# A change to a kernel

A Trainium2 kernel in raw Bass for eight cores. Each change is traced through the code before it is run; then its result is given, and at the end why.

## The inputs

From the reference program:

~~~python
D_MODEL = 1024
BATCH = 32
SEQ = 2048
DEPTH = 1
HEAD_DIM = 64
N_HEADS = D_MODEL // HEAD_DIM
N_HEADS_NA = N_HEADS // 2
N_HEADS_DIL = N_HEADS - N_HEADS_NA
GRID_W = 64
NA_ROWS_MAX = 8
NA_COLS = 16
DIL_PAIRS = ((128, 1), (512, 4), (2048, 16))
ROPE_THETA = 10000.0
N_GROUPS = 4
EXPERTS_PER_GROUP = 8
N_EXPERTS = N_GROUPS * EXPERTS_PER_GROUP
TOP_K_IN_GROUP = 2
D_EXPERT = 512
PLE_DIM = 256
EPS = 1e-6
NEG = -1e30
kernel_name = "hybrid_na_dilated_hiermoe_encoder"
def setup_inputs(seed: int = 0) -> dict:
    key = jax.random.key(seed)
    ks = jax.random.split(key, 23)
    f32 = jnp.float32
    D = D_MODEL
    na_w = N_HEADS_NA * HEAD_DIM
    dil_w = N_HEADS_DIL * HEAD_DIM
    def nrm(k, shape, sc):
        return sc * jax.random.normal(k, shape, f32)
    def gain(k, shape):
        return 1.0 + 0.05 * jax.random.normal(k, shape, f32)
    return {
        "x": nrm(ks[0], (BATCH, SEQ, D), 1.0),
        "p": nrm(ks[1], (DEPTH, BATCH, SEQ, PLE_DIM), 1.0),
        "g_attn": gain(ks[2], (DEPTH, D)),
        "w_qkv": nrm(ks[3], (DEPTH, D, 3 * D), D ** -0.5),
        "q_norm_na": gain(ks[4], (DEPTH, HEAD_DIM)),
        "k_norm_na": gain(ks[5], (DEPTH, HEAD_DIM)),
        "rpb_na": nrm(ks[6], (DEPTH, N_HEADS_NA, 2 * NA_ROWS_MAX - 1, 2 * NA_COLS - 1), 0.5),
        "q_norm_dil": gain(ks[7], (DEPTH, HEAD_DIM)),
        "k_norm_dil": gain(ks[8], (DEPTH, HEAD_DIM)),
        "g_out_na": gain(ks[9], (DEPTH, na_w)),
        "g_out_dil": gain(ks[10], (DEPTH, dil_w)),
        "w_o": nrm(ks[11], (DEPTH, D, D), D ** -0.5),
        "g_ffn": gain(ks[12], (DEPTH, D)),
        "w_router_group": nrm(ks[13], (DEPTH, D, N_GROUPS), D ** -0.5),
        "b_router_group": nrm(ks[14], (DEPTH, N_GROUPS), 0.01),
        "w_router_expert": nrm(ks[15], (DEPTH, N_GROUPS, D, EXPERTS_PER_GROUP), D ** -0.5),
        "b_router_expert": nrm(ks[16], (DEPTH, N_GROUPS, EXPERTS_PER_GROUP), 0.01),
        "w_exp_gate": nrm(ks[17], (DEPTH, N_EXPERTS, D, D_EXPERT), D ** -0.5),
        "w_exp_up": nrm(ks[18], (DEPTH, N_EXPERTS, D, D_EXPERT), D ** -0.5),
        "w_exp_down": nrm(ks[19], (DEPTH, N_EXPERTS, D_EXPERT, D), D_EXPERT ** -0.5),
        "g_ple": gain(ks[20], (DEPTH, D)),
        "w_ple_gate": nrm(ks[21], (DEPTH, D, D), D ** -0.5),
        "w_ple_proj": nrm(ks[22], (DEPTH, PLE_DIM, D), PLE_DIM ** -0.5),
    }
~~~

## The kernel

This version passes the check below. Parts that the changes do not touch are left out, as marked.

~~~python
import contextlib
import heapq
import numpy as np
import concourse.bass as bass
import concourse.mybir as mybir
from concourse.bass_utils import run_bass_kernel_spmd
F32 = mybir.dt.float32
BF16 = mybir.dt.bfloat16
U8 = mybir.dt.uint8
I32 = mybir.dt.int32
ALU = mybir.AluOpType
AF = mybir.ActivationFunctionType
AX = mybir.AxisListType
S = 2048
D = 1024
NCH = 16
NCORES = 8
EPS = 1e-6
SEM_EPOCH = 12000
class Buf:
    __slots__ = ("name", "last_w", "readers", "excl")
    def __init__(self, name="", excl=False):
        self.name = name
        self.last_w = None
        self.readers = []
        self.excl = excl
class Inst:
    __slots__ = ("eng", "fn", "deps", "is_dma", "dsem", "need_inc", "sem", "val", "odeps", "cost")
    def __init__(self, eng, fn, is_dma, dsem):
        self.eng = eng
        self.fn = fn
        self.deps = []
        self.is_dma = is_dma
        self.dsem = dsem
        self.need_inc = False
        self.sem = None
        self.val = None
        self.odeps = []
        self.cost = None
class DmaSem:
    def __init__(self, name, group=False, free=False):
        self.name = name
        self.free = free
        self.group = group
        self.count = 0
        self.handle = None
class Prog:
    ENGS = ("pe", "act", "dve", "pool", "sp")
    def __init__(self, nc):
        self.nc = nc
        self.E = {"pe": nc.tensor, "act": nc.scalar, "dve": nc.vector, "pool": nc.gpsimd, "sp": nc.sync}
        self.insts = []
        self.dsems = []
        self.last = {}
        self.dmas_since = []
        self.bar_deps = []
        self.bar_pending = set()
    def dma_sem(self, name, group=False, free=False):
        s = DmaSem(name, group, free)
        self.dsems.append(s)
        return s
    def barrier(self):
        carry = list(self.bar_deps) if self.bar_pending else []
        self.bar_deps = list(self.last.values()) + list(self.dmas_since) + carry
        self.bar_pending = set(self.ENGS)
        self.dmas_since = []
    def op(self, eng, fn, reads=(), writes=(), dsem=None, indep=False, extra=()):
        ins = Inst(eng, fn, dsem is not None, dsem)
        deps = {}
        xr = [b for b in reads if b.excl]
# ... lines 71 to 76 left out
        for b in reads_d:
            if b.last_w is not None:
                deps[id(b.last_w)] = b.last_w
        for b in writes_d:
            if b.last_w is not None:
                deps[id(b.last_w)] = b.last_w
            for r in b.readers:
                deps[id(r)] = r
        if eng in self.bar_pending:
            self.bar_pending.discard(eng)
            for d in self.bar_deps:
                if d.is_dma or d.eng != eng:
                    deps[id(d)] = d
        for d in extra:
            deps[id(d)] = d
        for d in deps.values():
            if d is ins:
                continue
            ins.odeps.append(d)
            if d.eng == "pe" and eng == "pe" and not d.is_dma and dsem is None:
                continue
            ins.deps.append(d)
            d.need_inc = True
        for b in reads:
            b.readers.append(ins)
        for b in writes:
            b.last_w = ins
            b.readers = []
        self.insts.append(ins)
        if ins.is_dma:
            if not dsem.free:
                self.dmas_since.append(ins)
        else:
            self.last[eng] = ins
        return ins
    def reorder(self, i0):
        seg = self.insts[i0:]
        n = len(seg)
        pos = {id(x): i for i, x in enumerate(seg)}
        succ = [[] for _ in range(n)]
        npred = [0] * n
        first, lastd = {}, {}
        for i, x in enumerate(seg):
            pre = {pos[id(d)] for d in x.odeps if id(d) in pos}
            if x.eng in first:
                pre.add(first[x.eng])
            else:
                first[x.eng] = i
            if x.is_dma:
                if id(x.dsem) in lastd:
                    pre.add(lastd[id(x.dsem)])
                lastd[id(x.dsem)] = i
            for p in pre:
                succ[p].append(i)
            npred[i] = len(pre)
        base = {"pe": (0.25, 0.0), "act": (0.4, 0.0), "dve": (0.4, 0.0), "pool": (0.4, 0.0), "sp": (0.35, 0.0)}
        free = {k: 0.0 for k in self.ENGS}
        fut = {k: [] for k in self.ENGS}
        rdy = {k: [] for k in self.ENGS}
        avail = [0.0] * n
        for i in range(n):
            if npred[i] == 0:
                heapq.heappush(fut[seg[i].eng], (0.0, i))
        out = []
        while len(out) < n:
            best = None
            for k in self.ENGS:
                t = free[k]
                while fut[k] and fut[k][0][0] <= t:
                    heapq.heappush(rdy[k], heapq.heappop(fut[k])[1])
                if rdy[k]:
                    s = t
                elif fut[k]:
                    s = fut[k][0][0]
                else:
                    continue
                if best is None or s < best[0]:
                    best = (s, k)
            s, k = best
            while fut[k] and fut[k][0][0] <= s:
                heapq.heappush(rdy[k], heapq.heappop(fut[k])[1])
            i = heapq.heappop(rdy[k])
            x = seg[i]
            if x.is_dma:
                c = 0.35 if k == "sp" else 1.0
                done = s + c + (x.cost or 4.0)
            else:
                c = x.cost or base[k][0]
                done = s + c
            free[k] = s + c
            out.append((s, i))
            for j in succ[i]:
                y = seg[j]
                r = done + (0.06 if y.eng == k and not x.is_dma else 0.22)
                if y.eng == k and not x.is_dma and k == "pe":
                    r = done
                if avail[j] < r:
                    avail[j] = r
                npred[j] -= 1
                if npred[j] == 0:
                    heapq.heappush(fut[y.eng], (avail[j], j))
        self.est = max(free.values())
        self.insts[i0:] = [seg[i] for _, i in out]
        for x in self.insts[i0:]:
            if not x.is_dma:
                self.last[x.eng] = x
    def emit(self, stack, final_wait=()):
        nc = self.nc
        ecount = {k: 0 for k in self.E}
        eepoch = {k: 0 for k in self.E}
        for ins in self.insts:
            if ins.is_dma:
                ins.dsem.count += 16
                ins.sem = ins.dsem
                ins.val = ins.dsem.count
            elif ins.need_inc:
                if ecount[ins.eng] >= SEM_EPOCH:
                    ecount[ins.eng] = 0
                    eepoch[ins.eng] += 1
# ... lines 196 to 199 left out
        for k in self.E:
            for ep in range(eepoch[k] + 1):
                handles[(k, ep)] = stack.enter_context(nc.semaphore(f"s_{k}_{ep}"))
        for s in self.dsems:
            s.handle = stack.enter_context(nc.semaphore(f"d_{s.name}"))
        self.nsem = len(handles) + len(self.dsems)
        waited = {k: {} for k in self.E}
        nwait = 0
        for ins in self.insts:
            e = self.E[ins.eng]
            need = {}
            for d in ins.deps:
                key = d.sem
                val = d.sem.count if (d.is_dma and d.sem.group) else d.val
                if need.get(key, 0) < val:
                    need[key] = val
            w = waited[ins.eng]
            for key, val in need.items():
                if w.get(key, 0) >= val:
                    continue
                w[key] = val
# ... lines 221 to 223 left out
            bi = ins.fn(e)
            if ins.is_dma:
                bi.then_inc(ins.dsem.handle, 16)
            elif ins.need_inc:
                bi.then_inc(handles[ins.sem], 1)
# ... lines 229 to 231 left out
class Arena:
    def __init__(self, nc, stack, nbytes):
        self.t = stack.enter_context(nc.sbuf_tensor("arena", [128, nbytes], U8))
        self.n = nbytes
        self.top = 0
        self.peak = 0
    def alloc(self, shape, dtype):
        isz = 2 if dtype == BF16 else 4
        n = int(np.prod(shape))
        size = (n * isz + 63) // 64 * 64
        off = self.top
        self.last_off = off
        self.top += size
        self.peak = max(self.peak, self.top)
        assert self.top <= self.n, f"SBUF arena overflow {self.top} > {self.n}"
        ap = self.t[:, off:off + n * isz].bitcast(dtype)
        if len(shape) == 2:
            ap = ap.rearrange("p (a b) -> p a b", a=shape[0])
        elif len(shape) == 3:
            ap = ap.rearrange("p (a b c) -> p a b c", a=shape[0], b=shape[1])
        return ap
def _rope_tables():
    half = 32
    inv = np.float32(10000.0) ** (-(np.arange(half, dtype=np.float32) / np.float32(half)))
    ang = np.arange(S, dtype=np.float32)[:, None] * inv[None, :].astype(np.float32)
    return np.cos(ang).astype(np.float32), np.sin(ang).astype(np.float32)
def _na_structure():
# ... lines 259 to 266 left out
    for dl in range(-3, 4):
        tiles.append(np.tile(colm, (2, 2)).astype(np.float32))
        tdelta.append(dl + 3)
    lists = []
    for qc in range(16):
        lst = []
        for kc in range(16):
            dl = kc - qc
            vm = np.zeros((128, 128), bool)
            for kr in range(2):
                for qr in range(2):
                    r2 = 2 * kc + kr
                    r = 2 * qc + qr
                    if row_start[r] <= r2 < row_start[r] + 8:
                        vm[kr * 64:(kr + 1) * 64, qr * 64:(qr + 1) * 64] = colm
            if not vm.any():
                continue
            assert abs(dl) <= 3
# ... lines 285 to 297 left out
def _na_bias_gather_index():
    p = np.arange(128)
    f = np.arange(128)
    kr = (p // 64)[:, None, None]
    kcol = (p % 64)[:, None, None]
    qr = (f // 64)[None, None, :]
    c = (f % 64)[None, None, :]
    dl = (np.arange(7) - 3)[None, :, None]
    ri = np.clip(2 * dl + kr - qr + 7, 0, 14) + 0 * c
    ci = np.clip(kcol - c + 15, 0, 30) + 0 * dl
    return ri.astype(np.int64), ci.astype(np.int64)
_NA_TILES, _NA_TDELTA, _NA_LISTS = _na_structure()
NT_NA = _NA_TILES.shape[1]
def _runs(ids):
    out = []
    s = 0
    for i in range(1, len(ids) + 1):
        if i == len(ids) or ids[i] != ids[i - 1] + 1:
            out.append((s, i - s))
            s = i
    return out
NE_X = 32
NT_MAX = 256
NWB = 5
QEND = 0.88
def build_program(nseq=4):
    nc = bass.Bass("TRN2", target_bir_lowering=False)
    def din(name, shape):
        return nc.dram_tensor(name, list(shape), F32, kind="ExternalInput").ap()
# ... lines 327 to 332 left out
    biasG = din("biasG", [8, 128, 7 * 128])
# ... lines 334 to 351 left out
    out = nc.dram_tensor("out", [nseq, S, D], F32, kind="ExternalOutput").ap()
    NTOK = nseq * S
    NCK = NTOK // 128
    CAP = NTOK
    RPE = CAP // 128
    NT = 2 * NTOK // 128 + NE_X
    dXM = nc.dram_tensor("dXM", [NTOK, D], F32).ap()
    dH = nc.dram_tensor("dH", [NTOK, D], BF16).ap()
    dPerm = nc.dram_tensor("dPerm", [NE_X * CAP, 2], I32).ap()
    dW = [nc.dram_tensor(f"dW{i}", [NE_X, 128, 2048], BF16).ap() for i in range(6)]
    dY = nc.dram_tensor("dY", [NT * 128, D], F32).ap()
    dHT = nc.dram_tensor("dHT", [NCH, 128, D], BF16).ap()
    dV = nc.dram_tensor("dV", [NCH, 128, 384], BF16).ap()
    dWq = nc.dram_tensor("dWq", [4, 128, 6144], BF16).ap()
    dWo = nc.dram_tensor("dWo", [2, 128, 4096], BF16).ap()
    dEB = nc.dram_tensor("dEB", [8, 128, NT_NA * 128], BF16).ap()
    dRp = nc.dram_tensor("dRp", [NCH, 128, 256], F32).ap()
    dTbl = nc.dram_tensor("dTbl", [2 * 128, 4], I32).ap()
    P = Prog(nc)
    stack = contextlib.ExitStack()
    ARN = 212736
    ar = Arena(nc, stack, ARN)
    AR0 = nc.sbuf_base - ARN
    ps = [stack.enter_context(nc.psum_tensor(f"ps{i}", [128, 512], F32))[:, :] for i in range(8)]
    bPS = [Buf(f"ps{i}", excl=True) for i in range(8)]
    def op(eng, fn, r=(), w=(), dsem=None, indep=False, extra=(), cost=None):
        x = P.op(eng, fn, r, w, dsem, indep, extra)
        x.cost = cost
        return x
    def fe(a):
        return int(np.prod(a.shape[1:]))
    def mm(o, lhsT, rhs, st, sp, r, w):
        c = max(0.06, fe(rhs) / 1950.0) * (4.0 if rhs.dtype == F32 else 1.0)
        op("pe", lambda e: e.matmul(o, lhsT=lhsT, rhs=rhs, start=st, stop=sp), r, w, cost=c)
    def tr(o, i, idn, r, w):
        op("pe", lambda e: e.transpose(o, i, idn), r, w, cost=0.3 if i.dtype == F32 else 0.07)
    def act(o, i, func, r, w, **kw):
        c = 0.17 + 0.00085 * fe(i) + (0.2 if "accum_out" in kw else 0.0)
        op("act", lambda e: e.activation(out=o, in_=i, func=func, **kw), r, w, cost=c)
    def tt(eng, o, a, b, opx, r, w):
        n = fe(o)
        if eng == "pool":
            c = 0.45 + 0.15 * n
        elif a.dtype == F32 or o.dtype == F32:
            c = 0.14 + 0.00107 * n
        else:
            c = 0.11 + 0.00062 * n
        op(eng, lambda e: e.tensor_tensor(out=o, in0=a, in1=b, op=opx), r, w, cost=c)
    def ts(eng, o, a, s1, s2, op0, op1, r, w):
        c = 0.25 if eng == "pool" else 0.12 + 0.00062 * fe(o)
        if s2 is None:
            op(eng, lambda e: e.tensor_scalar(out=o, in0=a, scalar1=s1, scalar2=None, op0=op0), r, w, cost=c)
        else:
            op(eng, lambda e: e.tensor_scalar(out=o, in0=a, scalar1=s1, scalar2=s2, op0=op0, op1=op1), r, w, cost=c)
    def stt(o, a, sc, b, op0, op1, r, w):
        op("dve", lambda e: e.scalar_tensor_tensor(out=o, in0=a, scalar=sc, in1=b, op0=op0, op1=op1), r, w,
           cost=0.2 + 0.00107 * fe(o))
    def cp(eng, o, i, r, w):
        if eng == "act":
            op("act", lambda e: e.copy(out=o, in_=i), r, w, cost=0.17 + 0.00083 * fe(o))
        else:
            op(eng, lambda e: e.tensor_copy(out=o, in_=i), r, w, cost=0.14 + 0.00107 * fe(o))
    def red(o, i, opx, r, w):
        op("dve", lambda e: e.tensor_reduce(out=o, in_=i, axis=AX.X, op=opx), r, w, cost=0.14 + 0.00106 * fe(i))
    def recip(o, i, r, w):
        op("dve", lambda e: e.reciprocal(out=o, in_=i), r, w, cost=0.15 + 0.0068 * fe(o))
    def dma(eng, o, i, r, w, dsem, indep=False):
        return op(eng, lambda e: e.dma_start(out=o, in_=i), r, w, dsem, indep)
    def gather(o, src_ap, idx, r, w, dsem):
        op("pool", lambda e: e.indirect_dma_start(out=o, out_offset=None, in_=src_ap,
                                                  in_offset=bass.IndirectOffsetOnAxis(ap=idx, axis=0)), r, w, dsem)
    def scatter(dst_ap, i, idx, r, w, dsem):
        op("pool", lambda e: e.indirect_dma_start(out=dst_ap, out_offset=bass.IndirectOffsetOnAxis(ap=idx, axis=0),
                                                  in_=i, in_offset=None), r, w, dsem)
    ident_f = ar.alloc([128], F32)
    ident_b = ar.alloc([128], BF16)
# ... lines 428 to 436 left out
    run = ar.alloc([5, NE_X], F32)
    persist_top = ar.top
    Wr = ar.alloc([8, 36], F32)
    brow = ar.alloc([36], F32)
# ... lines 441 to 445 left out
    QKT = [ar.alloc([4, S], BF16) for _ in range(2)]
    VT = [ar.alloc([NCH, 384], BF16) for _ in range(2)]
# ... lines 448 to 450 left out
    EB = [ar.alloc([NT_NA, 128], BF16) for _ in range(2)]
# ... lines 452 to 458 left out
    XT = [ar.alloc([D], F32) for _ in range(3)]
    htmp = [ar.alloc([D], F32) for _ in range(2)]
    junk = ar.alloc([D], BF16)
    col = [ar.alloc([4], F32) for _ in range(6)]
    setup_top = ar.top
    V23 = [ar.alloc([NCH, 384], BF16) for _ in range(2)]
    OT = [ar.alloc([4, S], BF16) for _ in range(2)]
    mainA_top = ar.top
    ar.top = setup_top
    hTf = ar.alloc([8, 128], F32)
    Lg = ar.alloc([4, 36], F32)
# ... lines 470 to 472 left out
    rk = [ar.alloc([4, NE_X], F32) for _ in range(2)]
    ar.top = mainA_top
    bC, bTri, bC2 = Buf("consts"), Buf("tri"), Buf("consts2")
    bWp, bWo = Buf("wp"), Buf("wo")
# ... lines 477 to 481 left out
    bPm = [Buf() for _ in range(6)]
    bEB = [Buf(), Buf()]
    bNf, bQb, bRp, bS8, bRb, bHt = ([Buf(), Buf()] for _ in range(6))
    bBt, bSqT, bHTf, bJ, bL, bRt = (Buf() for _ in range(6))
    bXT = [Buf() for _ in range(3)]
# ... lines 487 to 497 left out
    bDWo = [Buf(), Buf()]
    bDEB = [Buf() for _ in range(8)]
    bDRp = Buf()
    CONST = [bC, bC2]
    sC = P.dma_sem("const", group=True)
    sSc = P.dma_sem("scat", group=True, free=True)
    sCast = P.dma_sem("wcast", group=True, free=True)
    sPz = P.dma_sem("permz")
    sWp = P.dma_sem("wple", group=True, free=True)
    sG3 = P.dma_sem("g3")
    sWp_ = P.dma_sem("wp")
    sWo_ = P.dma_sem("wo")
    sHl = [P.dma_sem(f"hl{i}") for i in range(3)]
    sHs = [P.dma_sem(f"hs{i}") for i in range(3)]
    sVs = [P.dma_sem(f"vs{i}") for i in range(2)]
    sV23 = [P.dma_sem(f"v23{i}") for i in range(2)]
    sEBl = [P.dma_sem(f"ebl{i}") for i in range(2)]
    sRp = [P.dma_sem(f"rp{i}") for i in range(2)]
    sXl_ = [P.dma_sem(f"xa{i}") for i in range(3)]
    sXs = [P.dma_sem(f"xs{i}") for i in range(3)]
    sDh = [P.dma_sem(f"dh{i}") for i in range(2)]
    sSet = [P.dma_sem(f"set{i}") for i in range(4)]
    finals = []
    dma("sp", ident_f, c_ident[:, :], [], [bC], sC, True)
    dma("sp", cidx, c_idx[:, 0:2], [], [bC], sC, True)
    dma("sp", crow, c_row[0:1, :].to_broadcast([128, 264]), [], [bC], sC, True)
    dma("sp", Wr, c_wr.rearrange("p (k j) -> p k j", j=36), [], [bC], sC, True)
    dma("sp", brow, c_vec[0:1, 2048:2084].to_broadcast([128, 36]), [], [bC], sC, True)
    dma("sp", gain_na, c_vec[0:1, 0:512].to_broadcast([128, 512]), [], [bC], sC, True)
    dma("sp", g_ffn_bc, g_ffn[0:1, :].to_broadcast([128, D]), [], [bC], sC, True)
    dma("pool", tri, c_tri[:, :], [], [bTri], P.dma_sem("tri"))
    dma("pool", Mx, c_mx[:, :], [], [bTri], P.dma_sem("mx"))
    op("pool", lambda e: e.memset(ones_b, 1.0), [], [bC2])
    op("pool", lambda e: e.memset(mhalf, -0.5), [], [bC2])
    op("pool", lambda e: e.memset(epsc, EPS), [], [bC2])
    cp("dve", ident_b, ident_f, [bC], [bC2])
    ts("dve", gain_na[:, 0:256], gain_na[:, 0:256], 0.125, None, ALU.mult, None, [bC], [bC2])
    ts("dve", run[:, 0, :], crow[:, 0:32], float(CAP), None, ALU.mult, None, [bC], [bRun])
    for i in range(2):
        for z in (64, 256):
            op("pool", lambda e, i=i, z=z: e.memset(VT[i][:, :, z:z + 64], 1.0), [], bV[i])
    ncast = [0]
    def cast_part():
        n = ncast[0]
        if n >= 6 * NE_X:
            return
        ncast[0] += 1
        e, m = n // 6, n % 6
        src = (w_eg, w_eu, w_ed)[m // 2][e, :, 2048 * (m % 2):2048 * (m % 2) + 2048]
        dma("pool", dW[m][e], src, [], [bDW], sCast, True)
    def rsqrt(v, n, b, scale=1.0):
        act(v, v, AF.Ln, [b] + CONST, [b], scale=scale, bias=epsc)
        act(v, v, AF.Exp, [b], [b], scale=-0.5)
    stmp = {}
    def setup_steps():
        st = []
        ar.top = setup_top
        wf = [ar.alloc([4, 768], F32) for _ in range(2)]
        wb = ar.alloc([8, 768], BF16)
# ... lines 557 to 560 left out
        tb = ar.alloc([NCH, 4, 64], F32).rearrange("p c (m t) j -> p c m t j", m=2)
        assert ar.top <= mainA_top
        bW1 = [Buf(), Buf()]
        bW2, bCs, bTb = Buf(), Buf(), Buf()
        dma("sp", gat, g_attn[:, :], [], [bC], sC, True)
        dma("sp", got, c_gout[:, :], [], [bC], sC, True)
        dma("sp", cs[:, 0], c_cos.rearrange("(c p) j -> p c j", p=128), [], [bC], sC, True)
        dma("sp", cs[:, 1], c_sin.rearrange("(c p) j -> p c j", p=128), [], [bC], sC, True)
        dma("sp", gd, c_gd[0:1, :].to_broadcast([128, 256]), [], [bC], sC, True)
        def wq(p):
            def go():
                for h in range(2):
                    dma("sp", wf[h], w_qkv[p, :, 3072 * h:3072 * h + 3072].rearrange("p (k n) -> p k n", k=4), [],
                        [bW1[h]], sSet[h])
                    for k in range(4):
                        ts("dve", wb[:, 4 * h + k, :], wf[h][:, k, :], gat[:, 4 * h + k:4 * h + k + 1], None, ALU.mult,
                           None, [bW1[h]] + CONST, [bW2])
                dma("sp", dWq[p], wb.rearrange("p k n -> p (k n)"), [bW2], [bDWq[p]], sSet[2])
            return go
        def rp():
            for t in range(2):
                for m in range(2):
                    for h in range(2):
                        g = gd[:, 64 * t + 32 * (h ^ m):64 * t + 32 * (h ^ m) + 32]
                        o = tb[:, :, m, t, 32 * h:32 * h + 32]
                        sc = 0.125 if t == 0 else 1.0
                        if m == 1 and h == 0:
                            sc = -sc
                        stt(o, cs[:, m], sc, g.unsqueeze(1).to_broadcast([128, NCH, 32]), ALU.mult, ALU.mult,
                            CONST, [bTb])
            dma("sp", dRp.rearrange("c p n -> p c n"), tb.rearrange("p c m t j -> p c (m t j)"), [bTb], [bDRp], sSet[3])
        def wo_(g):
            def go():
                for h in range(2):
                    w2 = wf[h][:, 0:4, :].rearrange("p k n -> p (k n)")[:, 0:2048].rearrange("p (k n) -> p k n", k=2)
                    dma("sp", w2, w_o[g * 512 + 256 * h:g * 512 + 256 * h + 256, :].rearrange("(k p) n -> p k n", p=128),
                        [], [bW1[h]], sSet[h])
                    o2 = wb.rearrange("p k n -> p (k n)")[:, 2048 * h:2048 * h + 2048].rearrange("p (k n) -> p k n", k=2)
                    for k in range(2):
                        ts("dve", o2[:, k, :], w2[:, k, :], got[:, 4 * g + 2 * h + k:4 * g + 2 * h + k + 1], None,
                           ALU.mult, None, [bW1[h]] + CONST, [bW2])
                dma("sp", dWo[g], wb.rearrange("p k n -> p (k n)")[:, 0:4096], [bW2], [bDWo[g]], sSet[2])
            return go
        def eb(h):
            def go():
                bt = htmp[0][:, 0:896].rearrange("p (t f) -> p t f", f=128)
                nm = XTn
                e_ = EB[h % 2]
                dma("sp", bt, biasG[h].rearrange("p (t f) -> p t f", f=128), [], [bHt[0]], sSet[0])
                act(bt, bt, AF.Exp, [bHt[0]], [bHt[0]])
                for t in range(NT_NA):
                    pos = 6 - t if t < 7 else t
                    tt("dve", e_[:, pos, :], bt[:, _NA_TDELTA[t], :], nm[:, t, :], ALU.mult, [bHt[0]] + CONST,
                       [bEB[h % 2]])
                dma("sp", dEB[h], e_.rearrange("p t f -> p (t f)"), [bEB[h % 2]], [bDEB[h]], sSet[3])
            return go
        ar.top = setup_top
        XTn = QKT[1].rearrange("p a t -> p (a t)")[:, 0:2 * NT_NA * 128].bitcast(F32).rearrange("p (t f) -> p t f", f=128)
        dma("sp", XTn, c_na.rearrange("p (t f) -> p t f", f=128), [], [bC], sC, True)
        zI = QKT[1].rearrange("p a t -> p (a t)")[:, 4096:6144].bitcast(I32)
        def zero():
            bz = Buf()
            op("pool", lambda e: e.memset(zI, 0), [], [bz])
            nz = 2 * NE_X * CAP // 128
            dPz = dPerm.rearrange("(p n) o -> p (n o)", p=128)
            for z0 in range(0, nz, 1024):
                zl = min(1024, nz - z0)
                dma("sp", dPz[:, z0:z0 + zl], zI[:, 0:zl], [bz], [Buf()], sPz)
            stmp["zero"] = P.insts[-1]
        wq(0)()
        dma("sp", Wp.rearrange("p k n -> p (k n)"), dWq[0], [bDWq[0]], [bWp], sWp_)
        st += [eb(h) for h in range(8)]
        st += [wq(p) for p in range(1, 4)] + [rp, wo_(0), wo_(1), zero]
        return st
    QA, QB, M0, M1 = 4, 5, 6, 7
    SB = [0, 1]
    OB = [2, 3]
    def load_wp(p):
        dma("sp", Wp.rearrange("p k n -> p (k n)"), dWq[p], [bDWq[p]], [bWp], sWp_)
    def load_wo(g):
        dma("sp", Wo.rearrange("p k n -> p (k n)"), dWo[g], [bDWo[g]], [bWo], sWo_)
    def qkv_steps(s, p, par):
        is_na = p < 2
        xs = x[s].rearrange("(c p) d -> c p d", p=128)
        def hload(c):
            dma("sp", hT[c % 3].rearrange("p k t -> p (k t)"), dHT[c], [bDHT[c]], [bHT[c % 3]], sHl[c % 3])
        def xload(c):
            dma("sp", XT[c % 3], xs[c], [], [bXT[c % 3]], sXl_[c % 3])
        def norm(c):
# ... lines 650 to 653 left out
            rsqrt(cl, 1, bCol[i], 1.0 / D)
            ts("dve", hb, XT[c % 3], cl, None, ALU.mult, None, [bXT[c % 3], bCol[i]], [bHt[i]])
            m = M0 + i
            pt = ps[m].bitcast(BF16)
            for k in range(8):
                tr(pt[:, k * 128:(k + 1) * 128], hb[:, k * 128:(k + 1) * 128], ident_b, [bHt[i]] + CONST, [bPS[m]])
            cp("act", hT[c % 3], pt.rearrange("p (k t) -> p k t", k=8), [bPS[m]], [bHT[c % 3]])
            dma("sp", dHT[c], hT[c % 3].rearrange("p k t -> p (k t)"), [bHT[c % 3]], [bDHT[c]], sHs[c % 3])
        def rload(c):
            dma("sp", rope[c % 2].rearrange("p m t j -> p (m t j)"), dRp[c], [bDRp], [bRp[c % 2]], sRp[c % 2])
        def qk_mm(c):
            for k in range(8):
                mm(ps[QA], hT[c % 3][:, k, :], Wp[:, k, 0:512], k == 0, k == 7, [bHT[c % 3], bWp], [bPS[QA]])
        def v_mm(c):
            for k in range(8):
                mm(ps[QB][:, 0:256], hT[c % 3][:, k, :], Wp[:, k, 512:768], k == 0, k == 7,
                   [bHT[c % 3], bWp], [bPS[QB]])
        def post1(c):
            i = c % 2
            act(nf[i], ps[QA], AF.Square, [bPS[QA]], [bNf[i]])
            red(s8[i], nf[i].rearrange("p (h d) -> p h d", h=8), ALU.add, [bNf[i]], [bS8[i]])
            rsqrt(s8[i], 8, bS8[i], 1.0 / 64)
        def postv(c):
            vd = VT[par][:, c, :]
            v4 = vd.rearrange("p (a b j) -> p a b j", a=2, b=3)[:, :, 0:3:2, :]
            op("act", lambda e: e.copy(out=v4, in_=ps[QB][:, 0:256].rearrange("p (a b j) -> p a b j", a=2, b=2)),
               [bPS[QB]], [bV[par][c]])
            if not is_na:
                dma("sp", dV[c], vd, [bV[par][c]], [bDV[c]], sVs[c % 2])
        def post2(c):
# ... lines 684 to 688 left out
            else:
                for t in range(2):
# ... lines 691 to 697 left out
                    tt("dve", v4, v4, cg, ALU.mult, [bNf[i], bRp[i]], [bNf[i]])
                tt("dve", qb[i], nf[i], Bt, ALU.add, [bNf[i], bBt], [bQb[i]])
        def tr_(c):
            i = c % 2
            pt = ps[QB].bitcast(BF16)[:, 512:1024]
            for j in range(4):
                tr(pt[:, j * 128:(j + 1) * 128], qb[i][:, j * 128:(j + 1) * 128], ident_b, [bQb[i]] + CONST, [bPS[QB]])
            cp("act", QKT[par][:, :, c * 128:(c + 1) * 128], pt.rearrange("p (a t) -> p a t", a=4),
               [bPS[QB]], [bQK[par][c]])
# ... lines 707 to 709 left out
        else:
            st.append(lambda: (hload(0), hload(1)))
        if not is_na:
            st.append(lambda: rload(0))
        for c in range(NCH + 1):
# ... lines 715 to 731 left out
    def v_lhsT(base, c, hl):
        a = base[:, c, :]
        o = 192 * (hl // 2) + 64 * (hl % 2)
        return a[:, o:o + 128]
    def units(p, hl, half):
# ... lines 737 to 771 left out
        def win(kt, q0, q1, L):
            a = max(q0, 128 * kt - 64, 0)
            b = min(q1, 128 * kt + 192, L)
            return a, b
# ... lines 776 to 803 left out
        for g in groups:
            ms = []
            for it in g:
# ... lines 807 to 812 left out
                L = 512 // it["st"]
# ... lines 814 to 823 left out
        group = p // 2
# ... lines 825 to 828 left out
        def eb_load(hl):
            h8 = 4 * (p % 2) + hl
            dma("sp", EB[hl % 2].rearrange("p t f -> p (t f)"), dEB[h8], [bDEB[h8]], [bEB[hl % 2]], sEBl[hl % 2])
# ... lines 832 to 900 left out
            def go():
                for bk in range(2):
                    b = OB[bk]
                    ro = slice(64 * sub, 64 * sub + 64)
                    rdn = slice(64 - 64 * sub, 128 - 64 * sub)
                    q4 = 2 * half + bk
                    r_ = rb[bk]
                    act(r_[ro, :], ps[b][rdn, :], AF.Ln, [bPS[b]], [bRb[bk]])
                    act(r_[ro, :], r_[ro, :], AF.Exp, [bRb[bk]], [bRb[bk]], scale=-1.0)
                    tt("dve", OT[group][ro, gp, 512 * q4:512 * q4 + 512], ps[b][ro, :], r_[ro, :], ALU.mult,
                       [bPS[b], bRb[bk]], [bOT[group][gp][q4]])
# ... lines 912 to 942 left out
    def v23_load():
        for vi, f in ((0, 4), (1, 16)):
            if vi == 0:
                for kt in range(4):
                    src = dV[4 * kt:4 * kt + 4].rearrange("c p n -> (c p) n").rearrange("(p r) n -> p r n", r=4)
                    dst = V23[0].rearrange("p (r k) n -> p k r n", k=4)[:, kt]
                    dma("sp", dst, src, bDV, [bV23[0], bHTf, bL, bRt], sV23[0])
            else:
                src = dV.rearrange("c p n -> (c p) n").rearrange("(p r) n -> p r n", r=16)
                dma("sp", V23[1], src, bDV, [bV23[1], bHTf, bL, bRt], sV23[1])
    def wo_steps(s, g, chunks):
# ... lines 954 to 956 left out
        def load(c):
            dma("sp", XT[c % 3], src[c], [bXM[s * NCH + c]] if g else [], [bXT[c % 3]], sXl_[c % 3])
        def stat(q4):
            for pr in range(4):
                act(sqT[:, pr, :], OT[g][:, pr, 512 * q4:512 * q4 + 512], AF.Square, [bOT[g][pr][q4]], [bSqT])
            for c4 in range(4):
                for pr in range(4):
                    mm(ps[M0][:, c4:c4 + 1], sqT[:, pr, 128 * c4:128 * c4 + 128], ones_b[:, 0:1], pr == 0, pr == 3,
                       [bSqT] + CONST, [bPS[M0]])
            act(col[2], ps[M0][:, 0:4], AF.Ln, [bPS[M0]] + CONST, [bCol[2]], scale=1.0 / 512, bias=epsc)
            act(col[2], col[2], AF.Exp, [bCol[2]], [bCol[2]], scale=-0.5)
        def wo(c):
            X = XT[c % 3]
            for db in range(2):
                m = M0 + db
                for pr in range(4):
                    mm(ps[m], OT[g][:, pr, 128 * c:128 * c + 128], Wo[:, pr, 512 * db:512 * db + 512], pr == 0, pr == 3,
                       [bOT[g][pr][c // 4], bWo], [bPS[m]])
                xs = X[:, 512 * db:512 * db + 512]
                stt(xs, ps[m], col[2][:, c % 4:c % 4 + 1], xs, ALU.mult, ALU.add, [bPS[m], bCol[2], bXT[c % 3]], [bXT[c % 3]])
            dma("sp", dst[c], X, [bXT[c % 3]], [bXM[s * NCH + c]], sXs[c % 3])
        def ffn_a(c):
            i = c % 2
            X = XT[c % 3]
            cl = col[3 + i][:, 0:1]
            act(junk, X, AF.Square, [bXT[c % 3]], [bJ, bCol[3 + i]], accum_out=cl)
            rsqrt(cl, 1, bCol[3 + i], 1.0 / D)
            stt(htmp[i], X, cl, g_ffn_bc, ALU.mult, ALU.mult, [bXT[c % 3], bCol[3 + i]] + CONST, [bHt[i]])
            dma("pool", dH[s * S + c * 128:s * S + (c + 1) * 128, :], htmp[i], [bHt[i]], [bDHs[i]], sDh[i])
        def ffn_b(c):
            i = c % 2
            for k in range(8):
                m = M0 + k // 4
                tr(ps[m][:, (k % 4) * 128:(k % 4 + 1) * 128], htmp[i][:, k * 128:(k + 1) * 128], ident_f,
                   [bHt[i]] + CONST, [bPS[m]])
            cp("act", hTf[:, 0:4, :], ps[M0].rearrange("p (k t) -> p k t", k=4), [bPS[M0]], [bHTf])
            cp("dve", hTf[:, 4:8, :], ps[M1].rearrange("p (k t) -> p k t", k=4), [bPS[M1]], [bHTf])
            for k in range(8):
                mm(ps[M0][:, 0:36], hTf[:, k, :], Wr[:, k, :], k == 0, k == 7, [bHTf] + CONST, [bPS[M0]])
            tt("dve", Lg[:, c % 4, :], ps[M0][:, 0:36], brow, ALU.add, [bPS[M0]] + CONST, [bL])
# ... lines 997 to 1008 left out
    def route(G):
        R = [rtmp[:, i, :, :] for i in range(10)]
        rd = [bL, bRt] + CONST
        wr = [bRt]
        L = Lg
        def b3(ap2, n):
            return ap2.unsqueeze(2).to_broadcast([128, 4, n])
        def one_first(o, v, m, n):
            tt("dve", o, v, b3(m, n), ALU.is_equal, rd, wr)
            t = R[9][:, :, 0:n]
            tt("dve", t, o, crow[:, 256:256 + n].unsqueeze(1).to_broadcast([128, 4, n]), ALU.mult, rd, wr)
            mx = R[8][:, :, 0]
            red(mx, t, ALU.max, rd, wr)
            tt("dve", o, t, b3(mx, n), ALU.is_equal, rd, wr)
# ... lines 1023 to 1091 left out
    def merge(streams):
        prog = []
        for i, (l, a, b) in enumerate(streams):
            for j in range(len(l)):
                prog.append((a + (b - a) * (j + 0.5) / len(l), i, j))
        for _, i, j in sorted(prog):
            streams[i][0][j]()
# ... lines 1099 to 1105 left out
    WHY = "the table holds indices made by the routing arithmetic, which stay in range for all counts"
    def setup_phase():
# ... lines 1108 to 1112 left out
        T = ar.alloc([NE_X], F32)
# ... lines 1114 to 1119 left out
        E = [ar.alloc([NE_X], F32) for _ in range(2)]
# ... lines 1121 to 1139 left out
        def lookup(o, c3, rowvec):
            tt("dve", tmp, c3, rowvec.unsqueeze(1).to_broadcast([128, 2, NE_X]), ALU.mult, rd, wr)
            red(o, tmp, ALU.add, rd, wr)
        ej, ejm, it, row, tf = (ar.alloc([2], F32) for _ in range(5))
# ... lines 1144 to 1213 left out
    def own(name, a, b):
        ar.alloc([a, b], BF16)
        t = nc.alloc_sbuf_tensor_at(name, [128, a * b], BF16, offset=AR0 + ar.last_off)
        return t[:, :].rearrange("p (a b) -> p a b", a=a)
    def expert_phase(W, bW0, mid):
# ... lines 1219 to 1221 left out
        bHt = [Buf() for _ in range(2)]
# ... lines 1223 to 1235 left out
        def g_(j):
            gather(hG[j % 4], dH[:, :], permI[:, j:j + 1], [bPermI, bDH], [bHg[j % 4]], sGa[j % 4])
        def t_(j):
            for k in range(8):
                tr(pT[:, k * 128:(k + 1) * 128], hG[j % 4][:, k * 128:(k + 1) * 128], ident_b,
                   [bHg[j % 4]] + CONST, [bPS[0]])
            cp("act", hGT[j % 2], pT.rearrange("p (k t) -> p k t", k=8), [bPS[0]], [bHt[j % 2]])
        def temps(tag, i0, i1, loads):
            out_ = []
            for i in range(i0, i1):
                for nm in (f"{tag}_tmp_{i}",) + ((f"{tag}_tmp_load_arena_{i}",) if loads else ()):
                    try:
                        nc.lookup_reg(nm)
                    except ValueError:
                        continue
                    out_.append(nm)
            return out_
        def free(e, names):
            for nm in names:
                e.free_register(bass.RegisterHandle(nm, e.engine))
        def wmm(o, lhsT, j, k, st, sp, r, w, extra=()):
# ... lines 1257 to 1286 left out
        def ta(j):
            for k in range(4):
                tr(pA[:, k * 128:(k + 1) * 128], av[j % 2][:, k * 128:(k + 1) * 128], ident_b,
                   [bAv[j % 2]] + CONST, [bPS[1]])
            cp("act", aT[j % 2], pA[:, 0:512].rearrange("p (k t) -> p k t", k=4), [bPS[1]], [bAt[j % 2]])
        def dn(j):
            y = Yt[j % 3]
            for db in range(2):
                b = 6 + db
                for f in range(4):
                    dlast[j] = wmm(ps[b][:, :], aT[j % 2][:, f, :], j, 16 + 2 * f + db, f == 0, f == 3,
                                   [bAt[j % 2]], [bPS[b]])
                cp("dve", y[:, db * 512:(db + 1) * 512], ps[b][:, :], [bPS[b]], [bYt[j % 3]])
            dma("sp", dY[128 * j:128 * j + 128, :], y, [bYt[j % 3]], [bYd[j % 3]], sY[j % 3])
# ... lines 1301 to 1336 left out
    def final_phase(Wpg, Wpp, bWp):
        NX = 8
        XM = [ar.alloc([D], F32) for _ in range(NX)]
# ... lines 1340 to 1360 left out
        def load(c):
            dma("sp", XM[c % NX], dXM[128 * c:128 * c + 128, :], [bXM[c]], [bXl[c % NX]], sXl[c % NX])
        def loadp(g):
            dma("pool", pb[g % 3], pflat[512 * g:512 * g + 512, :].rearrange("(c p) f -> p c f", p=128),
                [], [bPb[g % 3]], sPb[g % 3])
        def addy(c, k):
            op("pool", lambda e: e.indirect_dma_start(
                out=XM[c % NX], out_offset=None, in_=dY[:, :],
                in_offset=bass.IndirectOffsetOnAxis(ap=posI[:, k, c:c + 1], axis=0), compute_op=ALU.add),
               [bPosI] + bYd, [bXl[c % NX]], sY1[k][c % NX])
        def stat(c):
            i = c % 4
            act(junk, XM[c % NX], AF.Square, [bXl[c % NX]], [bJ, bSq[i]], accum_out=sq[i])
            ts("pool", sq[i], sq[i], 1.0 / D, EPS, ALU.mult, ALU.add, [bSq[i]], [bSq[i]])
            tt("pool", sq[i], sq[i], mhalf[:, 0:1], ALU.pow, [bSq[i]] + CONST, [bSq[i]])
        def hrow(c):
            stt(h3[c % 2], XM[c % NX], sq[c % 4], g_bc3, ALU.mult, ALU.mult,
                [bXl[c % NX], bSq[c % 4], bG3], [bH3[c % 2]])
        def trans(c):
            n = c % 2
            pt = ps[n][:, :].bitcast(BF16)
            for k in range(8):
                tr(pt[:, k * 128:(k + 1) * 128], h3[n][:, k * 128:(k + 1) * 128], ident_b, [bH3[n]] + CONST, [bPS[n]])
            cp("act", h3T[n], pt.rearrange("p (k t) -> p k t", k=8), [bPS[n]], [bH3T[n]])
            p2 = ps[2 + n][:, :].bitcast(BF16)
            for k in range(2):
                tr(p2[:, k * 128:(k + 1) * 128], pb[(c // 4) % 3][:, c % 4, k * 128:(k + 1) * 128], ident_b,
                   [bPb[(c // 4) % 3]] + CONST, [bPS[2 + n]])
            cp("act", pTb[n], p2[:, 0:256].rearrange("p (k t) -> p k t", k=2), [bPS[2 + n]], [bPTb[n]])
        def gate(c, db):
            n = c % 2
            pg, pp = 4 + db, 6 + db
            for k in range(2):
                mm(ps[pp][:, :], pTb[n][:, k, :], Wpp[:, k, db * 512:(db + 1) * 512], k == 0, k == 1,
                   [bPTb[n], bWp], [bPS[pp]])
            for k in range(8):
                mm(ps[pg][:, :], h3T[n][:, k, :], Wpg[:, k, db * 512:(db + 1) * 512], k == 0, k == 7,
                   [bH3T[n], bWp], [bPS[pg]])
        def outp(c, db):
            o = ost[c % 3]
            cs = slice(db * 512, (db + 1) * 512)
            act(sg[db], ps[4 + db][:, :], AF.Sigmoid, [bPS[4 + db]], [bSg[db]])
            tt("dve", sg[db], ps[6 + db][:, :], sg[db], ALU.mult, [bPS[6 + db], bSg[db]], [bSg[db]])
            tt("dve", o[:, cs], sg[db], XM[c % NX][:, cs], ALU.add, [bSg[db], bXl[c % NX]], [bOs[c % 3]])
        def store(c):
            dma("sp", oflat[128 * c:128 * c + 128, :], ost[c % 3], [bOs[c % 3]], [Buf()], sOo[c % 3])
        for c in range(-7, NCK):
            def ok(v):
                return 0 <= v < NCK
# ... lines 1410 to 1417 left out
            if ok(c):
                gate(c, 0)
            if ok(c + 1):
                hrow(c + 1)
                trans(c + 1)
            if ok(c):
                outp(c, 0)
                gate(c, 1)
            if ok(c + 2):
                stat(c + 2)
            if ok(c):
                outp(c, 1)
                store(c)
    tokF = XT[0][:, 0:NCK]
    dma("sp", tokF, c_idx[:, 2:2 + NCK], [], [bXT[0]], sXl_[0])
    cp("dve", tokw[:, 0, :, 0], tokF, [bXT[0]], [bC2])
    cp("dve", tokw[:, 1, :, 0], tokF, [bXT[0]], [bC2])
    setup = setup_steps()
    merge([(qkv_steps(0, 0, 0), 0.0, 1.0), (setup, 0.0, 0.95)])
    P.barrier()
    iA = len(P.insts)
    load_wp(1)
    nslot = 4 * nseq
    for t in range(nslot):
        s, p = t // 4, t % 4
        streams = []
        if p >= 2:
            v23_load()
        streams.append((attn_steps(s, p, t % 2), 0.0, 1.0))
        if t + 1 < nslot:
            q = qkv_steps((t + 1) // 4, (t + 1) % 4, (t + 1) % 2)
            if t + 2 < nslot:
                q.append(lambda t=t: load_wp((t + 2) % 4))
            streams.append((q, 0.0, QEND))
        if p == 2:
            load_wo(0)
            streams.append((wo_steps(s, 0, list(range(16))), 0.0, 0.95))
        elif p < 2 and s > 0:
            if p == 0:
                load_wo(1)
# ... lines 1458 to 1462 left out
    merge([(wo_steps(nseq - 1, 1, list(range(16))), 0.0, 1.0)])
    while ncast[0] < 6 * NE_X:
        cast_part()
    P.reorder(iA)
    P.barrier()
    ar.top = persist_top
    permI = ar.alloc([256], I32)
    slotw = ar.alloc([256], F32)
# ... lines 1471 to 1475 left out
    bG3 = Buf("g3")
    mark_c = ar.top
    ar.alloc([NWB, 12288], BF16)
    W6 = [nc.alloc_sbuf_tensor_at(f"wx{m}", [128, NWB * 2048], BF16, offset=AR0 + ar.last_off + NWB * 4096 * m)
# ... lines 1480 to 1486 left out
    def mid():
        positions(Bv)
        dma("pool", Wpg, w_pg.rearrange("(k p) n -> p k n", p=128), [], [bWp], sWp, True)
        dma("sp", g_bc3, g_ple[0:1, :].to_broadcast([128, D]), [], [bG3], sG3)
        dma("pool", Wpp, w_pp.rearrange("(k p) n -> p k n", p=128), [], [bWp], sWp, True)
    expert_phase(W6, bW0, mid)
    P.barrier()
    ar.top = mark_c
    final_phase(Wpg, Wpp, bWp)
    fw = finals
    P.emit(stack, final_wait=fw)
    build_program.info = dict(ninst=len(P.insts), nwait=P.nwait, nsem=P.nsem, sbuf_peak=ar.peak)
    return nc
def _host_inputs(inp, nseq_per_core, ncores):
# ... lines 1501 to 1506 left out
    cvec[0, 0:256] = np.tile(f32(inp["q_norm_na"]).reshape(64), 4)
    cvec[0, 256:512] = np.tile(f32(inp["k_norm_na"]).reshape(64), 4)
    cvec[0, 512:768] = np.tile(f32(inp["q_norm_dil"]).reshape(64), 4)
    cvec[0, 768:1024] = np.tile(f32(inp["k_norm_dil"]).reshape(64), 4)
# ... lines 1511 to 1517 left out
    def pack(w, k):
        w = f32(w)
        n = w.shape[2]
        return np.ascontiguousarray(w.reshape(32, k, 128, n).transpose(0, 2, 1, 3).reshape(32, 128, k * n))
# ... lines 1522 to 1529 left out
    def step(f):
        v = np.array([f(e) for e in range(32)], np.float32)
        d = np.zeros(32, np.float32)
        d[:31] = v[1:] - v[:-1]
        return d
# ... lines 1535 to 1585 left out
def kernel(**inputs):
    B = np.asarray(inputs["x"]).shape[0]
    nseq = B // NCORES
    nc = build_program(nseq=nseq)
    maps = _host_inputs(inputs, nseq, NCORES)
    res = run_bass_kernel_spmd(nc, maps, core_ids=list(range(NCORES)))
    outs = [np.asarray(r["out"], dtype=np.float32) for r in res.results]
    return np.concatenate(outs, axis=0)
~~~

## The check

Each version is built for the chip and then run in the instruction-level simulator with its race detector on. The run must end, and the outputs must be finite and agree with the reference within bounds. A version can fail by a data race, a semaphore race, a deadlock, NaN or inf, wrong values, a read of memory that it has not written, or a refusal by the build. The simulator fills memory that was never written with NaN and refuses most reads of bytes that still belong to an earlier tile.

## Change 1, to the kernel above

~~~diff
--- before.py
+++ after.py
@@ -1,5 +1,4 @@
 import contextlib
-import heapq
 import numpy as np
 import concourse.bass as bass
 import concourse.mybir as mybir
@@ -44,6 +43,30 @@
         self.group = group
         self.count = 0
         self.handle = None
+def _push(h, x):
+    h.append(x)
+    i = len(h) - 1
+    while i and h[(i - 1) // 2] > x:
+        h[i] = h[(i - 1) // 2]
+        i = (i - 1) // 2
+    h[i] = x
+def _pop(h):
+    top, x = h[0], h.pop()
+    n = len(h)
+    if n:
+        i = 0
+        while True:
+            c = 2 * i + 1
+            if c >= n:
+                break
+            if c + 1 < n and h[c + 1] < h[c]:
+                c += 1
+            if h[c] >= x:
+                break
+            h[i] = h[c]
+            i = c
+        h[i] = x
+    return top
 class Prog:
     ENGS = ("pe", "act", "dve", "pool", "sp")
     def __init__(self, nc):
@@ -115,9 +138,15 @@
         pos = {id(x): i for i, x in enumerate(seg)}
         succ = [[] for _ in range(n)]
         npred = [0] * n
-        first, lastd = {}, {}
+        first, lastd, grp = {}, {}, {}
+        for i, x in enumerate(seg):
+            if x.is_dma and x.dsem.group:
+                grp.setdefault(id(x.dsem), set()).add(i)
         for i, x in enumerate(seg):
             pre = {pos[id(d)] for d in x.odeps if id(d) in pos}
+            for d in x.odeps:
+                if d.is_dma and d.dsem.group and not d.dsem.free:
+                    pre |= grp.get(id(d.dsem), set())
             if x.eng in first:
                 pre.add(first[x.eng])
             else:
@@ -136,14 +165,14 @@
         avail = [0.0] * n
         for i in range(n):
             if npred[i] == 0:
-                heapq.heappush(fut[seg[i].eng], (0.0, i))
+                _push(fut[seg[i].eng], (0.0, i))
         out = []
         while len(out) < n:
             best = None
             for k in self.ENGS:
                 t = free[k]
                 while fut[k] and fut[k][0][0] <= t:
-                    heapq.heappush(rdy[k], heapq.heappop(fut[k])[1])
+                    _push(rdy[k], _pop(fut[k])[1])
                 if rdy[k]:
                     s = t
                 elif fut[k]:
@@ -154,8 +183,8 @@
                     best = (s, k)
             s, k = best
             while fut[k] and fut[k][0][0] <= s:
-                heapq.heappush(rdy[k], heapq.heappop(fut[k])[1])
-            i = heapq.heappop(rdy[k])
+                _push(rdy[k], _pop(fut[k])[1])
+            i = _pop(rdy[k])
             x = seg[i]
             if x.is_dma:
                 c = 0.35 if k == "sp" else 1.0
@@ -174,7 +203,7 @@
                     avail[j] = r
                 npred[j] -= 1
                 if npred[j] == 0:
-                    heapq.heappush(fut[y.eng], (avail[j], j))
+                    _push(fut[y.eng], (avail[j], j))
         self.est = max(free.values())
         self.insts[i0:] = [seg[i] for _, i in out]
         for x in self.insts[i0:]:
@@ -516,7 +545,7 @@
     sXl_ = [P.dma_sem(f"xa{i}") for i in range(3)]
     sXs = [P.dma_sem(f"xs{i}") for i in range(3)]
     sDh = [P.dma_sem(f"dh{i}") for i in range(2)]
-    sSet = [P.dma_sem(f"set{i}") for i in range(4)]
+    sSet = [P.dma_sem(f"set{i}") for i in range(8)]
     finals = []
     dma("sp", ident_f, c_ident[:, :], [], [bC], sC, True)
     dma("sp", cidx, c_idx[:, 0:2], [], [bC], sC, True)
@@ -606,13 +635,13 @@
                 bt = htmp[0][:, 0:896].rearrange("p (t f) -> p t f", f=128)
                 nm = XTn
                 e_ = EB[h % 2]
-                dma("sp", bt, biasG[h].rearrange("p (t f) -> p t f", f=128), [], [bHt[0]], sSet[0])
+                dma("sp", bt, biasG[h].rearrange("p (t f) -> p t f", f=128), [], [bHt[0]], sSet[4])
                 act(bt, bt, AF.Exp, [bHt[0]], [bHt[0]])
                 for t in range(NT_NA):
                     pos = 6 - t if t < 7 else t
                     tt("dve", e_[:, pos, :], bt[:, _NA_TDELTA[t], :], nm[:, t, :], ALU.mult, [bHt[0]] + CONST,
                        [bEB[h % 2]])
-                dma("sp", dEB[h], e_.rearrange("p t f -> p (t f)"), [bEB[h % 2]], [bDEB[h]], sSet[3])
+                dma("sp", dEB[h], e_.rearrange("p t f -> p (t f)"), [bEB[h % 2]], [bDEB[h]], sSet[5 + h % 2])
             return go
         ar.top = setup_top
         XTn = QKT[1].rearrange("p a t -> p (a t)")[:, 0:2 * NT_NA * 128].bitcast(F32).rearrange("p (t f) -> p t f", f=128)
@@ -1433,7 +1462,9 @@
     cp("dve", tokw[:, 0, :, 0], tokF, [bXT[0]], [bC2])
     cp("dve", tokw[:, 1, :, 0], tokF, [bXT[0]], [bC2])
     setup = setup_steps()
+    iS = len(P.insts)
     merge([(qkv_steps(0, 0, 0), 0.0, 1.0), (setup, 0.0, 0.95)])
+    P.reorder(iS)
     P.barrier()
     iA = len(P.insts)
     load_wp(1)
~~~

### Trace

1. The hunks in order.
 - The `heapq` import goes; `_push` and `_pop` are added as plain list heaps.
 - `reorder` gains `grp`, the in-segment DMAs of each group semaphore, and adds them as predecessors of any instruction that depends on a group, non-free DMA.
 - Four heap call sites are renamed.
 - `sSet` grows from 4 to 8 semaphores.
 - In `eb(h)` the load of `bt` moves from `sSet[0]` to `sSet[4]`, and the store to `dEB[h]` from `sSet[3]` to `sSet[5 + h % 2]`.
 - `iS` is taken after `setup_steps()`, and `P.reorder(iS)` runs after the first merge, before the barrier.

2. Are the heaps right? `_push` appends, moves larger parents down, and places `x`. For [3] plus 1: i=1, the parent 3 > 1 moves to slot 1, and 1 lands in slot 0. In `_pop`, `top, x = h[0], h.pop()` evaluates `h[0]` first. With one element, n becomes 0 and the top is returned. With [1,3,2]: x=2, n=2, c=1, `c + 1 < n` is false, 3 >= 2 breaks, and `h[0]=2`. Entries carry a distinct index, so the order is total and the schedule of segment iA is what `heapq` gave. `reorder` is printed whole, and none of its calls still names `heapq`.

3. Can the group edges form a cycle? An instruction that is itself an `sC` DMA with an `sC` predecessor would put itself in `pre`, leaving `npred` above zero for ever. The only group, non-free semaphore printed is `sC`. Its DMAs are the constants before `setup_steps`, then `gat`, `got`, `cs`, `gd` and `XTn` inside `setup_steps`, all outside the nested step functions. They are issued when `setup_steps()` is called, and `iS = len(P.insts)` follows that call. So `grp` has no `sC` entry in either segment, and `grp.get(id(d.dsem), set())` is empty. They are also `indep=True`. Group waits take `d.sem.count`, the final total; all those increments are issued before iS, so no waiter in the segment stands ahead of one on the SP queue.

4. Does the new reorder lose a data edge? `odeps` receives every dependency before the PE-PE `continue`, so chains within PE are kept too. `pre` uses all of those within the segment. Output order is topological, and each engine stream is a subsequence of it, so waits cannot close a cycle.

5. Which memory in the segment is not covered by a `Buf`? `wf` is under `bW1[h]` and `wb` under `bW2` in both `wq` and `wo_`; `tb` is under `bTb`; `bt` lies in `htmp[0]` under `bHt[0]`, the same Buf that `norm` reads through `bHt[i]`; `EB` is under `bEB`. `XTn` is written before iS and only read inside, through `CONST`. `wf`, `wb` and `tb` lie between `setup_top` and `mainA_top`, over `V23` and `OT`; `qkv_steps(0, 0, 0)` has `is_na` true, and its printed lines touch neither.

6. Can `zero` now overwrite `XTn`? `zI` is columns 4096:6144 of flattened `QKT[1]`, and `XTn` is columns 0 to 256·NT_NA. They meet only if NT_NA exceeds 16, and `_na_structure` is partly left out. The memset writes a fresh `bz` and has no predecessor among the table reads, so even in the earlier order no wait held Pool behind those DVE reads. The checked version therefore already allowed this early memset with the race detector on; reordering adds no new overlap. The four `sPz` DMAs (nz = 4096, 1024 each) depend on the memset through `bz`.

7. PSUM: `v_mm` writes columns 0:256 of `QB` while `tr_` writes the upper half of the same bank. Could a transpose slip between two accumulating matmuls, given that the Trainium skill's PSUM page says a start clears bits over the whole bank? All of them write `bPS[QB]`, so each has an `odeps` edge to the previous writer, and reads by ACT depend on the last write. The chain keeps program order on that bank. `QA`, `M0` and `M1` have their own chains.

8. Semaphore values. `emit` numbers DMAs in list order after sorting, and `lastd` keeps one semaphore's DMAs in program order. The DMA page of the Trainium skill warns that two DMAs in flight on one semaphore can fill each other's count.
 - `sSet[4]`: the load for h=1 writes `bHt[0]`, so it waits on the `tt` reads for h=0, which follow the Exp that waited for 16. The same holds up to h=7, value 128.
 - `sSet[5]`: the store for h=0 gives 16; h=2 writes `EB[0]` only after waiting for that store, then its store gives 32. h=4 and h=6 end at 64. `sSet[6]` does likewise for odd h.
 - `sSet[0]` and `sSet[1]`: each reload of `wf[h]` waits for DVE reads that waited for the previous load. `wq(0)` supplies the first 16 before iS.
 - `sSet[2]`: the next `ts` into `wb` waits for the store before a further store exists.
 - `sSet[3]` now carries only `rp`, and `sSet[7]` is never incremented or waited on.
 - `sPz` has several in flight, but the barrier takes the maximum, 64, and `stmp["zero"]` is the last of them, still last under `lastd`.

9. The qkv semaphores: an `sXl_[c % 3]` load waits for the readers of `XT`; `tokF` used `sXl_[0]` earlier, and its two copies read it before `xload(0)` may write `bXT[0]`. An `sHs[c % 3]` store is waited on by the next write of `hT[c % 3]`. Both chains are in `odeps`. Bodies of `norm`, `post2` and the step list are partly left out.

10. The barrier after the segment: `reorder` rewrites `self.last` from the sorted list, so `bar_deps` names each engine's true last instruction, and `dmas_since` still holds every DMA, none of them free. The first instruction per engine in iA carries those edges and stays first. So writes of `QKT[1]`, `V23` and `OT` in iA follow the last `XTn` read and the `zI` DMAs. Is there a pending barrier inside iS? None is called before it.

11. Space: no SBUF or PSUM allocation changes. Four more semaphores join a printed list of a few dozen, against the 256 on the core, of which some are reserved; some allocations in hidden phases are not visible.

12. Weighing: no printed line gives a hazard. The riskiest new access is an `eb` load or store overtaking other setup DMAs, closed by `bHt[0]`, `bEB[h % 2]` and the split `sSet[4]`, `sSet[5 + h % 2]`. What remains is an untracked alias in the omitted lines. The forecast is that the check passes.

Verdict before the run: it passes the check (chance of passing: 88 in 100).

### Result

The version passed the check. It also gave the right result on a Trainium2 chip.

## Why change 1 passed

A near version failed with a semaphore race:

~~~text
SemaphoreRace: Activation (I-935) waits for semaphore $137 d_set0 >= 144, which can be met by SP (I-904) (incremented it to 144) and also by SP (I-932) (incremented it to 160): on hardware the wait may pass after either.
~~~

From that version to this one:

~~~diff
--- before.py
+++ after.py
@@ -546,5 +546,5 @@
     sXs = [P.dma_sem(f"xs{i}") for i in range(3)]
     sDh = [P.dma_sem(f"dh{i}") for i in range(2)]
-    sSet = [P.dma_sem(f"set{i}") for i in range(4)]
+    sSet = [P.dma_sem(f"set{i}") for i in range(8)]
     finals = []
     dma("sp", ident_f, c_ident[:, :], [], [bC], sC, True)
@@ -636,5 +636,5 @@
                 nm = XTn
                 e_ = EB[h % 2]
-                dma("sp", bt, biasG[h].rearrange("p (t f) -> p t f", f=128), [], [bHt[0]], sSet[0])
+                dma("sp", bt, biasG[h].rearrange("p (t f) -> p t f", f=128), [], [bHt[0]], sSet[4])
                 act(bt, bt, AF.Exp, [bHt[0]], [bHt[0]])
                 for t in range(NT_NA):
@@ -642,5 +642,5 @@
                     tt("dve", e_[:, pos, :], bt[:, _NA_TDELTA[t], :], nm[:, t, :], ALU.mult, [bHt[0]] + CONST,
                        [bEB[h % 2]])
-                dma("sp", dEB[h], e_.rearrange("p t f -> p (t f)"), [bEB[h % 2]], [bDEB[h]], sSet[3])
+                dma("sp", dEB[h], e_.rearrange("p t f -> p (t f)"), [bEB[h % 2]], [bDEB[h]], sSet[5 + h % 2])
             return go
         ar.top = setup_top
~~~

Reordering the setup segment lets DMAs that share a semaphore, but touch different buffers, be in flight together. The place that could most easily break is `sSet`. In the near version the `eb` load of `bt` used `sSet[0]`, the semaphore that `wq` and `wo_` use to load `wf[0]`. The first is ordered by `bHt[0]`, the second by `bW1[0]`, and neither waits for the other. `lastd` fixes only the order of issue.

The message shows it: on `d_set0`, SP (I-904) raises the count to 144 and SP (I-932) to 160, and Activation's wait for 144 can be met by either. In program order, which `lastd` keeps on one semaphore, `wq(0)` brings `sSet[0]` to 16, the eight `eb` loads bring it to 144, and the `wf[0]` load of `wq(1)` brings it to 160. So the waiting instruction is the `act(bt, bt, AF.Exp, ...)` of `eb(7)`, I-904 is its load, and I-932 is the `wf[0]` load.

The deciding rule is in the message and on the DMA skill page: two DMAs in flight on one semaphore can fill each other's count. With `sSet[4]` only the `bt` loads count there, and each next load waits, through `bHt[0]`, for the `tt` reads that follow the Exp wait. The stores moved from `sSet[3]`, shared with `rp` and both `EB` buffers, to `sSet[5 + h % 2]`; the message names no fault there, and that half alone is not run.

The trace in hindsight. Step 8 decided it: it took each `sSet` chain in use and found the wait between successive increments (128 on `sSet[4]`, 64 on each store semaphore, all recounted); for `sPz`, whose DMAs are in flight together, it relied on a wait for the full total of 64. It did not spell out that the old sharing of `sSet[0]` would fail. Step 1 is false in one count: the diff renames seven heap calls on five lines, not four call sites; nothing later rests on that number. Steps 6 and 9 rested partly on left-out lines: NT_NA and the bodies of `norm`, `post2` and the step list. Step 6 closed the `zI` overlap by the earlier version's pass, not by a printed bound. The pass settles that the simulator met no race in these places, and the chip run gave the right result.

To carry over. When a reorder is extended over a segment, check for each DMA semaphore that every increment which a wait did not count is ordered after that wait or after the increments that the wait counted, or that the semaphore is waited on only at its full total; users tied to different buffers, with no such order between them and with waits below the full total, need separate semaphores.
